# Initial zeroing of PSUM banks 4 and 7 on the Vector engine, and its ordering, in the paged decode attention block ("cache")

A Trainium2 kernel in raw Bass, reviewed for correctness before it was run.

## The reference

~~~python
import math, functools
import jax, jax.numpy as jnp
from jax import lax
import numpy as np
D_MODEL = 1024
BATCH = 1
SEQ = 256
DEPTH = 1
DEC_BATCH = 8
DEC_SEQ = 8
PAST_LEN = 2048
PAGE_SIZE = 128
N_META = 16
HEAD_DIM = 64
A_WIDTH = D_MODEL // 2
A_HEADS = A_WIDTH // HEAD_DIM
B_WIDTH = D_MODEL // 2
B_HEADS = B_WIDTH // HEAD_DIM
W_LORA = 64
A_LORA = 64
G_LORA = 128
A_PROJ = 3 * A_WIDTH + W_LORA + A_LORA + G_LORA
B_PROJ = 3 * B_WIDTH + B_HEADS
P_TOTAL = A_PROJ + B_PROJ + 2 * D_MODEL
N_GROUPS = 4
EXP_PER_GROUP = 8
N_EXPERTS = N_GROUPS * EXP_PER_GROUP
TOP_K_IN_GROUP = 2
EXPERT_FF = D_MODEL // 4
Q_BLOCK = 128
RMS_EPS = 1e-6
GN_EPS = 64e-5
NEG_INF = -1e30
kernel_name = 'rwkv7_fox_gated_hier_moe_step'
def rms_norm(x, w):
    xf = x.astype(jnp.float32)
    y = xf * lax.rsqrt(jnp.mean(xf * xf, axis=-1, keepdims=True) + RMS_EPS)
    return (y * w.astype(jnp.float32)).astype(x.dtype)
def rwkv_scan(s0, r, w, k, v, kk, a):
    tm = lambda u: jnp.moveaxis(u.astype(jnp.float32), 1, 0)
    xs = (tm(r), tm(w), tm(k), tm(v), tm(kk), tm(kk * a))
    def step(s, inp):
        r_t, w_t, k_t, v_t, kk_t, b_t = inp
        sa = jnp.einsum('bhvk,bhk->bhv', s, kk_t)
        s = s * w_t[:, :, None, :] - sa[..., None] * b_t[:, :, None, :] + v_t[..., None] * k_t[:, :, None, :]
        return s, jnp.einsum('bhvk,bhk->bhv', s, r_t)
    s_fin, o = lax.scan(step, s0.astype(jnp.float32), xs)
    return s_fin, jnp.moveaxis(o, 0, 1)
def rwkv_branch(za, shift0, s0, p):
    b, t, _ = za.shape
    za_prev = jnp.concatenate([shift0[:, None, :].astype(za.dtype), za[:, :-1]], axis=1)
    zs = za + (za_prev - za) * p['mu']
    i1, i2, i3 = A_WIDTH, 2 * A_WIDTH, 3 * A_WIDTH
    i4 = i3 + W_LORA
    i5 = i4 + A_LORA
    r, k, v = zs[..., :i1], zs[..., i1:i2], zs[..., i2:i3]
    wl, al, gl = zs[..., i3:i4], zs[..., i4:i5], zs[..., i5:]
    log_w = -math.exp(-0.5) * jax.nn.sigmoid((p['w0'] + jnp.tanh(wl) @ p['w2']).astype(jnp.float32))
    a = jax.nn.sigmoid((p['a0'] + al @ p['a2']).astype(jnp.float32))
    g = (jax.nn.sigmoid(gl) @ p['g2']).astype(jnp.float32)
    heads = lambda u: u.astype(jnp.float32).reshape(b, t, A_HEADS, HEAD_DIM)
    kk = heads(k * p['k_k'])
    kk = kk * lax.rsqrt(jnp.maximum(jnp.sum(kk * kk, axis=-1, keepdims=True), 1e-24))
    k_mod = k.astype(jnp.float32) * (1.0 + (a - 1.0) * p['k_a'].astype(jnp.float32))
    rh, kh, vh, ah, wh = heads(r), heads(k_mod), heads(v), heads(a), jnp.exp(heads(log_w))
    s_fin, o = rwkv_scan(s0, rh, wh, kh, vh, kk, ah)
    mean = jnp.mean(o, axis=-1, keepdims=True)
    var = jnp.mean(jnp.square(o - mean), axis=-1, keepdims=True)
    o = (o - mean) * lax.rsqrt(var + GN_EPS)
    o = o * p['lnx_w'].astype(jnp.float32).reshape(A_HEADS, HEAD_DIM) + p['lnx_b'].astype(jnp.float32).reshape(A_HEADS, HEAD_DIM)
    bonus = jnp.sum(rh * kh * p['r_k'].astype(jnp.float32), axis=-1, keepdims=True) * vh
    out = ((o + bonus).reshape(b, t, A_WIDTH) * g).astype(za.dtype)
    return out, s_fin, za[:, -1]
def fox_features(zb, f_bias, q_norm, k_norm):
    b, t, _ = zb.shape
    heads = lambda u: u.reshape(b, t, B_HEADS, HEAD_DIM)
    q = rms_norm(heads(zb[..., :B_WIDTH]), q_norm)
    k = rms_norm(heads(zb[..., B_WIDTH:2 * B_WIDTH]), k_norm)
    v = heads(zb[..., 2 * B_WIDTH:3 * B_WIDTH])
    log_f = jax.nn.log_sigmoid((zb[..., 3 * B_WIDTH:] + f_bias).astype(jnp.float32))
    return q, k, v, log_f
def fox_attend(q, c_q, pos_q, k, v, c_k, pos_k):
    s = jnp.einsum('bqhd,bkhd->bhqk', q.astype(jnp.float32), k.astype(jnp.float32)) * (HEAD_DIM ** -0.5)
    s = s + jnp.swapaxes(c_q, 1, 2)[:, :, :, None] - jnp.swapaxes(c_k, 1, 2)[:, :, None, :]
    s = jnp.where(pos_k[None, :] <= pos_q[:, None], s, NEG_INF)
    pr = jax.nn.softmax(s, axis=-1)
    return jnp.einsum('bhqk,bkhd->bqhd', pr, v.astype(jnp.float32))
def fox_prompt(q, k, v, log_f):
    b, L = q.shape[0], q.shape[1]
    c = jnp.cumsum(log_f, axis=1)
    pos = jnp.arange(L)
    o_meta = fox_attend(q[:, :N_META], c[:, :N_META], pos[:N_META],
                        k[:, :N_META], v[:, :N_META], c[:, :N_META], pos[:N_META])
    n_blk = (L - N_META) // Q_BLOCK
    def one_block(i):
        start = N_META + i * Q_BLOCK
        qb = lax.dynamic_slice_in_dim(q, start, Q_BLOCK, axis=1)
        cb = lax.dynamic_slice_in_dim(c, start, Q_BLOCK, axis=1)
        return fox_attend(qb, cb, start + jnp.arange(Q_BLOCK), k, v, c, pos)
    o_blk = lax.map(one_block, jnp.arange(n_blk))
    o_real = jnp.moveaxis(o_blk, 0, 1).reshape(b, n_blk * Q_BLOCK, B_HEADS, HEAD_DIM)
    return jnp.concatenate([o_meta, o_real], axis=1)
def fox_sample(q, k, v, log_f, k_past, v_past, lf_past):
    past, t = k_past.shape[1], q.shape[1]
    lf_past = lf_past.astype(jnp.float32)
    r_past = lax.cumsum(lf_past, axis=1, reverse=True) - lf_past
    c_new = jnp.cumsum(log_f, axis=1)
    keys = jnp.concatenate([k_past, k.astype(k_past.dtype)], axis=1)
    vals = jnp.concatenate([v_past, v.astype(v_past.dtype)], axis=1)
    c_k = jnp.concatenate([-r_past, c_new], axis=1)
    return fox_attend(q, c_new, past + jnp.arange(t), keys, vals, c_k, jnp.arange(past + t))
def token_mixer(h, shift0, s0, attend, p):
    xn = rms_norm(h, p['ln1'])
    z = xn @ p['w_in']
    c1 = A_PROJ
    c2 = c1 + B_PROJ
    c3 = c2 + D_MODEL
    za, zb, ga, gb = z[..., :c1], z[..., c1:c2], z[..., c2:c3], z[..., c3:]
    oa, s_new, shift_new = rwkv_branch(za, shift0, s0, p)
    q, k, v, log_f = fox_features(zb, p['f_bias'], p['q_norm'], p['k_norm'])
    ob = attend(q, k, v, log_f)
    b, t, _ = h.shape
    ob = ob.reshape(b, t, B_WIDTH).astype(h.dtype)
    merged = jax.nn.sigmoid(ga) * (oa @ p['proj_a']) + jax.nn.sigmoid(gb) * (ob @ p['proj_b'])
    return (merged @ p['w_out']).astype(h.dtype), (k, v, log_f, s_new, shift_new)
def hier_moe(x, router_grp, router_exp, w1, w3, w2):
    shp = x.shape
    xt = x.reshape(-1, D_MODEL)
    n_tok = xt.shape[0]
    grp_prob = jax.nn.softmax((xt @ router_grp).astype(jnp.float32), axis=-1)
    gp, gi = lax.top_k(grp_prob, 1)
    exp_logits = (xt @ router_exp).astype(jnp.float32).reshape(n_tok, N_GROUPS, EXP_PER_GROUP)
    sel = jnp.take_along_axis(exp_logits, gi[:, :, None], axis=1)[:, 0]
    ev, ei = lax.top_k(sel, TOP_K_IN_GROUP)
    ew = jax.nn.softmax(ev, axis=-1) * gp
    eid = gi * EXP_PER_GROUP + ei
    combine = jnp.sum(jax.nn.one_hot(eid, N_EXPERTS, dtype=jnp.float32) * ew[..., None], axis=1)
    y = jnp.zeros((n_tok, D_MODEL), jnp.float32)
    for e in range(N_EXPERTS):
        hid = jax.nn.silu(xt @ w1[e]) * (xt @ w3[e])
        y = y + combine[:, e:e + 1] * (hid @ w2[e]).astype(jnp.float32)
    return y.astype(x.dtype).reshape(shp)
def setup_inputs(seed: int = 0) -> dict:
    key = jax.random.key(seed)
    keys = list(jax.random.split(key, 48))
    f32 = jnp.float32
    def nrm(shape, scale):
        return jax.random.normal(keys.pop(), shape, f32) * scale
    def gain(shape):
        return 1.0 + nrm(shape, 0.02)
    n_pages = PAST_LEN // PAGE_SIZE
    n_used = DEC_BATCH * n_pages
    n_phys = n_used + max(1, n_used // 4)
    f_center = jnp.linspace(1.0, 4.0, B_HEADS).astype(f32)
    inp = {}
    inp['x_prompt'] = nrm((BATCH, SEQ, D_MODEL), 1.0)
    inp['x_sample'] = nrm((DEC_BATCH, DEC_SEQ, D_MODEL), 1.0)
    inp['cache_k'] = nrm((DEPTH, n_phys, PAGE_SIZE, B_HEADS, HEAD_DIM), 1.0)
    inp['cache_v'] = nrm((DEPTH, n_phys, PAGE_SIZE, B_HEADS, HEAD_DIM), 1.0)
    inp['cache_logf'] = jax.nn.log_sigmoid(f_center + nrm((DEPTH, n_phys, PAGE_SIZE, B_HEADS), 1.0))
    inp['state_rwkv'] = nrm((DEPTH, DEC_BATCH, A_HEADS, HEAD_DIM, HEAD_DIM), 0.3)
    inp['state_shift'] = nrm((DEPTH, DEC_BATCH, A_PROJ), 1.0)
    inp['page_table'] = jax.random.permutation(keys.pop(), n_phys)[:n_used].reshape(DEC_BATCH, n_pages).astype(jnp.int32)
    inp['meta_tokens'] = nrm((N_META, D_MODEL), 1.0)
    inp['ln1_w'] = gain((DEPTH, D_MODEL))
    inp['w_in'] = nrm((DEPTH, D_MODEL, P_TOTAL), D_MODEL ** -0.5)
    inp['rwkv_mu'] = jax.random.uniform(keys.pop(), (DEPTH, A_PROJ), f32)
    inp['rwkv_w0'] = nrm((DEPTH, A_WIDTH), 0.5)
    inp['rwkv_w2'] = nrm((DEPTH, W_LORA, A_WIDTH), 0.5 * W_LORA ** -0.5)
    inp['rwkv_a0'] = nrm((DEPTH, A_WIDTH), 0.1)
    inp['rwkv_a2'] = nrm((DEPTH, A_LORA, A_WIDTH), 0.5 * A_LORA ** -0.5)
    inp['rwkv_g2'] = nrm((DEPTH, G_LORA, A_WIDTH), G_LORA ** -0.5)
    inp['rwkv_k_k'] = 0.85 + nrm((DEPTH, A_WIDTH), 0.05)
    inp['rwkv_k_a'] = 1.0 + nrm((DEPTH, A_WIDTH), 0.05)
    inp['rwkv_r_k'] = nrm((DEPTH, A_HEADS, HEAD_DIM), 0.1)
    inp['rwkv_lnx_w'] = gain((DEPTH, A_WIDTH))
    inp['rwkv_lnx_b'] = nrm((DEPTH, A_WIDTH), 0.02)
    inp['fox_q_norm'] = gain((DEPTH, HEAD_DIM))
    inp['fox_k_norm'] = gain((DEPTH, HEAD_DIM))
    inp['fox_f_bias'] = f_center + nrm((DEPTH, B_HEADS), 0.05)
    inp['proj_a'] = nrm((DEPTH, A_WIDTH, D_MODEL), A_WIDTH ** -0.5)
    inp['proj_b'] = nrm((DEPTH, B_WIDTH, D_MODEL), B_WIDTH ** -0.5)
    inp['w_out'] = nrm((DEPTH, D_MODEL, D_MODEL), D_MODEL ** -0.5)
    inp['ln2_w'] = gain((DEPTH, D_MODEL))
    inp['router_grp'] = nrm((DEPTH, D_MODEL, N_GROUPS), D_MODEL ** -0.5)
    inp['router_exp'] = nrm((DEPTH, D_MODEL, N_EXPERTS), D_MODEL ** -0.5)
    inp['exp_w1'] = nrm((DEPTH, N_EXPERTS, D_MODEL, EXPERT_FF), D_MODEL ** -0.5)
    inp['exp_w3'] = nrm((DEPTH, N_EXPERTS, D_MODEL, EXPERT_FF), D_MODEL ** -0.5)
    inp['exp_w2'] = nrm((DEPTH, N_EXPERTS, EXPERT_FF, D_MODEL), EXPERT_FF ** -0.5)
    inp['ln_f'] = gain((D_MODEL,))
    return inp
def reference(x_prompt, x_sample, cache_k, cache_v, cache_logf, state_rwkv, state_shift, page_table,
              meta_tokens, ln1_w, w_in, rwkv_mu, rwkv_w0, rwkv_w2, rwkv_a0, rwkv_a2, rwkv_g2,
              rwkv_k_k, rwkv_k_a, rwkv_r_k, rwkv_lnx_w, rwkv_lnx_b, fox_q_norm, fox_k_norm, fox_f_bias,
              proj_a, proj_b, w_out, ln2_w, router_grp, router_exp, exp_w1, exp_w3, exp_w2, ln_f):
    b_p = x_prompt.shape[0]
    b_s = x_sample.shape[0]
    n_pages = page_table.shape[1]
    past = n_pages * PAGE_SIZE
    meta = jnp.broadcast_to(meta_tokens[None].astype(x_prompt.dtype), (b_p, N_META, D_MODEL))
    hp = jnp.concatenate([meta, x_prompt], axis=1)
    hs = x_sample
    out_p = ([], [], [], [], [])
    out_s = ([], [], [], [], [])
    for l in range(DEPTH):
        p = {'ln1': ln1_w[l], 'w_in': w_in[l], 'mu': rwkv_mu[l], 'w0': rwkv_w0[l], 'w2': rwkv_w2[l],
             'a0': rwkv_a0[l], 'a2': rwkv_a2[l], 'g2': rwkv_g2[l], 'k_k': rwkv_k_k[l], 'k_a': rwkv_k_a[l],
             'r_k': rwkv_r_k[l], 'lnx_w': rwkv_lnx_w[l], 'lnx_b': rwkv_lnx_b[l], 'q_norm': fox_q_norm[l],
             'k_norm': fox_k_norm[l], 'f_bias': fox_f_bias[l], 'proj_a': proj_a[l], 'proj_b': proj_b[l],
             'w_out': w_out[l]}
        shift0 = jnp.zeros((b_p, A_PROJ), hp.dtype)
        s0 = jnp.zeros((b_p, A_HEADS, HEAD_DIM, HEAD_DIM), jnp.float32)
        mix_p, st_p = token_mixer(hp, shift0, s0, fox_prompt, p)
        hp = hp + mix_p
        k_past = cache_k[l][page_table].reshape(b_s, past, B_HEADS, HEAD_DIM)
        v_past = cache_v[l][page_table].reshape(b_s, past, B_HEADS, HEAD_DIM)
        lf_past = cache_logf[l][page_table].reshape(b_s, past, B_HEADS)
        attend_s = functools.partial(fox_sample, k_past=k_past, v_past=v_past, lf_past=lf_past)
        mix_s, st_s = token_mixer(hs, state_shift[l], state_rwkv[l], attend_s, p)
        hs = hs + mix_s
        for lst, arr in zip(out_p, st_p):
            lst.append(arr)
        for lst, arr in zip(out_s, st_s):
            lst.append(arr)
        if l == DEPTH - 1:
            hp = hp[:, N_META:]
        hp = hp + hier_moe(rms_norm(hp, ln2_w[l]), router_grp[l], router_exp[l], exp_w1[l], exp_w3[l], exp_w2[l])
        hs = hs + hier_moe(rms_norm(hs, ln2_w[l]), router_grp[l], router_exp[l], exp_w1[l], exp_w3[l], exp_w2[l])
    y_prompt = rms_norm(hp, ln_f)
    y_sample = rms_norm(hs, ln_f)
    k_p, v_p, lf_p, rw_p, sh_p = (jnp.stack(a, axis=0) for a in out_p)
    k_s, v_s, lf_s, rw_s, sh_s = (jnp.stack(a, axis=0) for a in out_s)
    return (y_prompt, y_sample, k_p, v_p, lf_p, rw_p, sh_p, k_s, v_s, lf_s, rw_s, sh_s)
_drawn_inputs = setup_inputs
def setup_inputs(seed=0):
    import zlib
    import numpy as np
    out = dict(_drawn_inputs(seed))
    spreads = {}
    factors = {'rwkv_k_k': 17.218,
     'rwkv_lnx_w': 8.0,
     'rwkv_lnx_b': 16.571,
     'fox_q_norm': 33.203,
     'ln_f': 7.503,
     'ln2_w': 4.8}
    for name, (base, spread) in spreads.items():
        noise = np.random.default_rng([zlib.crc32(name.encode()), seed]).standard_normal(out[name].shape)
        drawn = base * np.exp(spread * noise) if base else spread * noise
        out[name] = __import__('jax').numpy.asarray(drawn.astype(out[name].dtype))
    for name, factor in factors.items():
        out[name] = (out[name] * factor).astype(out[name].dtype)
    return out
~~~

## The kernel before

This version failed with a data race:

~~~text
PsumBankConflict: PSUM bank conflict (core 0): PE WRITE(bank7) and the earlier DVE WRITE(bank7) both use PSUM bank 7, partitions 0-31, and nothing orders them: the earlier instruction is DVE instruction #596 and engine PE is only synchronized with DVE instructions through #595. Two engines may not access one 2048-byte PSUM bank within the same 32-partition quadrant at the same time, reads included and whether or not their bytes overlap (here partitions 0-127 on DVE and 0-31 on PE): the bank is one single-ported RAM per partition and the hardware does not arbitrate. On trn2 the NEFF runs to completion and NRT reports TRAINIUM_NC_ERROR_TYPE_PSUM_COLLISION (NRT_EXEC_COMPLETED_WITH_ERR, code 1004), a colliding read can return corrupted data and a colliding Activation or DVE write is mostly dropped; measured for every pairing of a PE write, an Activation read or write and a DVE read or write in one block, clean across quadrants and across banks. Order the two with a semaphore wait, or put them on different banks. (neuron-cc's scheduler fences such pairs, in a pass concourse does not run; Tile serializes the accesses to each PSUM bank.)
Prior Instruction I-5907 : DVE Memset out=[dt.float32@bank7_set:[[512, 128], [1, 128]]] mode=Const constant=0  update:S[cache_dve]++1
[cut]
~~~

Parts that the change does not touch are left out, as marked.

~~~python
import math
import concourse.bass as bass
from concourse import mybir
from contextlib import ExitStack
DM, SEQ, NMETA, HD = 1024, 256, 16, 64
DB, DS = 8, 8
PAGE, NPAGES = 128, 16
AW = BW = DM // 2
NH = AW // HD
NPAIR = NH // 2
LORA, GL = 64, 128
AP_ = 3 * AW + 2 * LORA + GL
NG, EPG, FF = 4, 8, 256
NE = NG * EPG
LP = NMETA + SEQ
NS = DB * DS
T = LP + NS
P = 128
KT = DM // P
ROWS = [P, P, T - 2 * P]
NT = len(ROWS)
ATILES = AP_ // P
ZC = 1 + LP + DB * (1 + DS)
TW = NT * P
CH = 16
NCH = LP // CH
DECAY = math.exp(-0.5)
RMS_EPS, GN_EPS, NEG = 1e-6, 64e-5, -1e30
SLOTS, SLOT = 8, 2048
CAP = 32
QE = P // CAP
NQD = NE // QE
MAXOV = 2 * (T - NMETA) // (CAP + 1)
MU, W0, A0, KK, KA, RK, LNW, LNB = (0, ATILES, ATILES + 4, ATILES + 8, ATILES + 12, ATILES + 16,
                                    ATILES + 20, ATILES + 24)
NPRM = ATILES + 28
# ... lines 37 to 62 left out
def build(nc, A, O):
    f32, i32 = mybir.dt.float32, mybir.dt.int32
    ALU, ACT, AX = mybir.AluOpType, mybir.ActivationFunctionType, mybir.AxisListType
# ... lines 66 to 68 left out
    def S(name):
        if name not in sems:
            sems[name] = nc.alloc_semaphore(name=name)
# ... lines 72 to 76 left out
    with ctx:
        NF = 53000
        arena = ctx.enter_context(nc.sbuf_tensor("arena", [P, NF], f32))
        pt_row = ctx.enter_context(nc.sbuf_tensor("pt_row", [1, DB * NPAGES], i32))
        pt_col = ctx.enter_context(nc.sbuf_tensor("pt_col", [P, 1], i32))
        bank = [ctx.enter_context(nc.psum_tensor(f"bank{i}", [P, 512], f32)) for i in range(8)]
# ... lines 83 to 474 left out
        NQ, NK = [P, P, NMETA], [P, 2 * P, LP]
        cases = [(e, i) for e in range(2) for i in range(NT)]
        C = len(cases)
# ... lines 478 to 593 left out
        AL, BE, KA_, RH, VV = range(5)
# ... lines 595 to 1115 left out
        NVX = 3
        vslot = slot[4:8] + [sp5(SLOT) for _ in range(NVX)]
        NV = len(vslot)
# ... lines 1119 to 1123 left out
            s = k % NV
            return (first_fill[4 + s] if s < 4 else 0) + 64 * (k // NV + 1)
        cache_fills = [kneed(DB - 1, s) for s in range(4)]
        cache_fills += [vneed(max(k for k in range(4 * DB) if k % NV == s)) for s in range(4)]
        def page_load(eng, dst, src, page, sem):
            eng.dma_start(dst, src[bass.ds(page, 1)].rearrange("a p n -> (a p) n")).then_inc(sem, 16)
        def page_part(s, n):
            return s[:, n * BW:(n + 1) * BW]
        with nc.Block("cache") as block:
            @block.sync
            def _(sp):
                sp.dma_start(vnew[:, 0, :], A_vs[0]).then_inc(S("vnew_in"), 16)
                for b in range(1, DB):
                    if b >= 2:
                        sp.wait_ge(S("att_ps"), b - 1)
                    sp.dma_start(vnew[:, b % 2, :], A_vs[b]).then_inc(S("vnew_in"), 16)
                    pages = []
                    for m in range(4):
                        pages += [sp.value_load(pt_row[0:1, b * NPAGES + 4 * m + n:b * NPAGES + 4 * m + n + 1])
                                  for n in range(4)]
                        sp.wait_ge(S("kT_done"), 4 * (b - 1) + m + 1)
                        for n in range(4):
                            page_load(sp, page_part(slot[m], n), A["ck"], pages[4 * m + n], full[m])
                    for m in (0, 3):
                        k = 4 * b + m
                        if k >= NV:
                            sp.wait_ge(S("pv_ps"), k - NV + 1)
                        for n in range(4):
                            page_load(sp, page_part(vslot[k % NV], n), A["cv"], pages[4 * m + n], vfull[k % NV])
                for n in range(4):
                    sp.wait_ge(S("kT_done"), 4 * (DB - 1) + n + 1)
                    sp.dma_start(slot[n], merge_load(n)).then_inc(full[n], 16)
                for n in range(4, SLOTS):
                    sp.wait_ge(S("pv_ps"), max(k for k in range(4 * DB) if k % NV == n - 4) + 1)
                    sp.dma_start(slot[n], merge_load(n)).then_inc(full[n], 16)
            @block.gpsimd
            def _(pool):
                ch = Chain(pool, S("cache_pool"))
                nc.gpsimd.indirect_dma_start(lfg, None, A["clf"], bass.IndirectOffsetOnAxis(ap=pt_col[:, 0:1], axis=0))\
                    .then_inc(S("lfg_in"), 16)
                ch(nc.gpsimd.memset(tri_key, 1.0))
                ch(nc.gpsimd.affine_select(out=tri_key, in_=tri_key, compare_op=ALU.is_gt, fill=0.0, base=0,
                                           pattern=[[-1, P]], channel_multiplier=1))
                ch(nc.gpsimd.memset(rsuf[:, DB * NPAGES * NH:], 0.0))
                pool.sem_inc(S("tri_ready"), 1)
                ch(nc.gpsimd.memset(qs, 0.0))
                pool.sem_inc(S("qs_zero"), 1)
                ch(nc.gpsimd.memset(hsel, 0.0))
                ch(nc.gpsimd.tensor_tensor(hs8, ident[:, 0:NH], ident[:, 32:32 + NH], add))
                for i in (2, 3):
                    ch(nc.gpsimd.tensor_tensor(hs8, hs8, ident[:, 32 * i:32 * i + NH], add))
                ch(nc.gpsimd.tensor_copy(hsel[:, :, 0:2 * DS].rearrange("p g (e q) -> p g e q", e=2),
                                         bc(hs8.rearrange("p (g e) -> p g e", e=2), 3, DS)))
                pool.sem_inc(S("hsel_ready"), 1)
            @block.tensor
            def _(pe):
                pe.wait_ge(S("lfg_in"), 16)
                lv = lfg.rearrange("p (k h) -> p k h", h=NH)
                for h in range(NH):
                    mm = nc.tensor.transpose(bank[h // 4][:, (h % 4) * P:(h % 4 + 1) * P], lv[:, :, h], ident)
                    if h % 4 == 3:
                        mm.then_inc(S("lfT_ps"), 1)
                for s in range(4):
                    for i in range(4):
                        mm = nc.tensor.matmul(bank[4 + s][32 * i:32 * i + 32, :], ident[:, 32 * s:32 * s + 32],
                                              q_all.rearrange("p b g c -> p (b g c)"), start=True, stop=True)
                    mm.then_inc(S("qs_ps"), 1)
                pe.wait_ge(S("tri_ready"), 1)
                pe.wait_ge(S("later_ready"), 1)
                for q in range(2):
                    nc.tensor.matmul(bank[2 + q][:, :], tri_key, lfT[:, 4 * q:4 * q + 4, :].rearrange("p h n -> p (h n)"),
                                     start=True, stop=False)
                    nc.tensor.matmul(bank[2 + q][:, :], ones, later[:, 4 * q:4 * q + 4, :].rearrange("p h n -> p (h n)"),
                                     start=False, stop=True).then_inc(S("rsuf_ps"), 1)
                def scores(b):
                    if b == 0:
                        pe.wait_ge(S("rsuf_sb"), 2)
                        pe.wait_ge(S("qs_sb"), 4)
                        pe.wait_ge(S("hsel_ready"), 1)
                    pe.wait_ge(S("kT_done"), 4 * b + 4)
                    for t in range(4):
                        e, d2 = divmod(t, 2)
                        for g in range(NPAIR):
                            j = 4 * g + 2 * e + d2
                            for i in range(4):
                                r = slice(32 * i, 32 * i + 32)
                                nc.tensor.matmul(bank[i][32 * g:32 * g + 32, :], qs[r, b, j, :], kT[r, j, :],
                                                 start=(t == 0), stop=False)
                    pe.wait_ge(S("rsT_done"), b + 1)
                    for g in range(NPAIR):
                        for i in range(4):
                            r = slice(32 * i, 32 * i + NH)
                            mm = nc.tensor.matmul(bank[i][32 * g:32 * g + 32, :], hsel[r, g, :], rsT[r, b % 2, :],
                                                  start=False, stop=True)
                    mm.then_inc(S("sco_ps"), 1)
                    if b:
                        pe.wait_ge(S("pn_sb"), b)
                    else:
                        pe.wait_ge(S("o_zero"), 1)
                    for g in range(NPAIR):
                        nc.tensor.matmul(bank[4][32 * g:32 * g + 2 * DS, 0:DS], q_all[:, b, g, :],
                                         knT[:, g, b * DS:(b + 1) * DS], start=True, stop=False)
                    for g in range(NPAIR):
                        mm = nc.tensor.matmul(bank[4][32 * g:32 * g + 2 * DS, 0:DS],
                                              newmask[:, b, 2 * g:2 * g + 2, :].rearrange("p h q -> p (h q)"),
                                              ident[0:DS, 0:DS], start=False, stop=True)
                    mm.then_inc(S("scn_ps"), 1)
                def turn_probs(b):
                    pe.wait_ge(S("exp_done"), 5 * b + 5)
                    for n in range(NPAGES):
                        mm = nc.tensor.matmul(bank[5 + n // 8][:, (n % 8) * NH * DS:(n % 8 + 1) * NH * DS],
                                              pp[:, n, :], valid,
                                              start=True, stop=True)
                        if n % 8 == 7:
                            mm.then_inc(S("pT_ps"), 1)
                    nc.tensor.matmul(bank[4][0:DS, 64:64 + NH * DS], pn, valid, start=True, stop=True)\
                        .then_inc(S("pn_ps"), 1)
                def weigh(b):
                    pe.wait_ge(S("pT_sb"), 2 * b + 2)
                    for n in range(NPAGES):
                        k = 4 * b + n // 4
                        if n % 4 == 0:
                            pe.wait_ge(vfull[k % NV], vneed(k))
                        for g in range(NPAIR):
                            mm = nc.tensor.matmul(bank[7][32 * g:32 * g + 2 * DS, 0:P],
                                                  pT[:, n, 2 * DS * g:2 * DS * (g + 1)],
                                                  page_part(vslot[k % NV], n % 4)[:, g * P:(g + 1) * P],
                                                  start=(n == 0), stop=False)
                        if n % 4 == 3:
                            mm.then_inc(S("pv_ps"), 1)
                    pe.wait_ge(S("pn_sb"), b + 1)
                    pe.wait_ge(S("vnew_in"), 16 * (b + 1))
                    for g in range(NPAIR):
                        mm = nc.tensor.matmul(bank[7][32 * g:32 * g + 2 * DS, 0:P], pTn[:, 2 * DS * g:2 * DS * (g + 1)],
                                              vnew[:, b % 2, g * P:(g + 1) * P], start=False, stop=True)
                    mm.then_inc(S("att_ps"), 1)
                def turn_out(b):
                    pe.wait_ge(S("o_sb"), b + 1)
                    if b:
                        pe.wait_ge(S("ob_out"), b)
                    nc.tensor.matmul(bank[7][:, P:P + NH * DS], osb, valid, start=True, stop=True)\
                        .then_inc(S("oT_ps"), 1)
                scores(0)
                for b in range(DB):
                    turn_probs(b)
                    if b < DB - 1:
                        scores(b + 1)
                    weigh(b)
                    turn_out(b)
            @block.scalar
            def _(act):
                for q in range(2):
                    act.wait_ge(S("lfT_ps"), q + 1)
                    nc.scalar.activation(lfT[:, 4 * q:4 * q + 4, :], bank[q][:, :].rearrange("p (h n) -> p h n", h=4),
                                         ACT.Copy).then_inc(S("lfT_sb"), 1)
                act.wait_ge(S("qs_zero"), 1)
                for s in range(4):
                    act.wait_ge(S("qs_ps"), s + 1)
                    nc.scalar.activation(qs.rearrange("p b (g s) c -> p b g s c", s=4)[:, :, :, s, 0:2 * DS],
                                         bank[4 + s][:, :].rearrange("p (b g c) -> p b g c", b=DB, g=NPAIR),
                                         ACT.Copy).then_inc(S("qs_sb"), 1)
                rv = rsuf[:, 0:DB * NPAGES * NH].rearrange("p (n h) -> p h n", h=NH)
                for q in range(2):
                    act.wait_ge(S("rsuf_ps"), q + 1)
                    nc.scalar.activation(rv[:, 4 * q:4 * q + 4, :], bank[2 + q][:, :].rearrange("p (h n) -> p h n", h=4),
                                         ACT.Copy).then_inc(S("rsuf_sb"), 1)
                for b in range(DB):
                    act.wait_ge(S("nm_ready"), b + 1)
                    if b:
                        act.wait_ge(S("sums_used"), b)
                        act.wait_ge(S("pn_ps"), b)
                    for i in range(5):
                        src, dst = ((bank[i][:, :].rearrange("p (n k) -> p n k", k=32), pp[:, :, 32 * i:32 * i + 32])
                                    if i < 4 else (bank[4][:, 0:DS], pn))
                        nc.scalar.activation(dst, src, ACT.Exp, bias=nm[:, 0:1], accum_out=sums[:, i:i + 1])\
                            .then_inc(S("exp_done"), 1)
                    act.wait_ge(S("pT_ps"), 2 * b + 1)
                    nc.scalar.activation(pT[:, 0:8, :].rearrange("p n c -> p (n c)"), bank[5][:, :], ACT.Copy)\
                        .then_inc(S("pT_sb"), 1)
                    if b < DB - 1:
                        for m in (1, 2):
                            k = 4 * (b + 1) + m
                            pages = [act.value_load(pt_row[0:1, 4 * k + n:4 * k + n + 1]) for n in range(4)]
                            if k >= NV:
                                act.wait_ge(S("pv_ps"), k - NV + 1)
                            for n in range(4):
                                page_load(act, page_part(vslot[k % NV], n), A["cv"], pages[n], vfull[k % NV])
            @block.vector
            def _(dve):
                ch = Chain(dve, S("cache_dve"))
                def turn_keys(b, m):
                    dve.wait_ge(full[m], kneed(b, m))
                    if b and m == 0:
                        dve.wait_ge(S("sco_ps"), b)
                    nc.vector.transpose(kT[:, :, 128 * m:128 * m + 128].rearrange("p j (n k) -> p n j k", n=4),
                                        slot[m].rearrange("p (n j k) -> p n j k", n=4, k=32)).then_inc(S("kT_done"), 1)
                def turn_bias(b):
                    src = bass.AP(rsuf.tensor, rsuf.offset + b * NPAGES * NH, [rsuf.ap[0], [NH, NPAGES], [1, 32]])
                    nc.vector.transpose(rsT[:, b % 2, :].rearrange("p (n k) -> p n k", k=32), src)\
                        .then_inc(S("rsT_done"), 1)
                ch(nc.vector.memset(bank[7][:, 0:P], 0.0))
                for m in (0, 1):
                    turn_keys(0, m)
                lt = later.rearrange("p h (b n) -> p (h b) n", n=NPAGES)
                lf_ = lfT.rearrange("p h (b n) -> p (h b) n", n=NPAGES)
                ch(nc.vector.memset(lt[:, :, NPAGES - 1], 0.0))
                dve.wait_ge(S("lfT_sb"), 2)
                for n in range(NPAGES - 2, -1, -1):
                    ch(nc.vector.tensor_tensor(lt[:, :, n], lt[:, :, n + 1], lf_[:, :, n + 1], add))
                dve.sem_inc(S("later_ready"), 1)
                for m in (2, 3):
                    turn_keys(0, m)
                dve.wait_ge(S("qs_sb"), 1)
                ch(nc.vector.memset(bank[4][:, 0:DS], 0.0))
                dve.sem_inc(S("o_zero"), 1)
                dve.wait_ge(S("rsuf_sb"), 2)
                dve.wait_ge(S("tri_ready"), 1)
                turn_bias(0)
                def scale_out(b):
                    dve.wait_ge(S("att_ps"), b + 1)
                    nc.vector.tensor_scalar(osb, bank[7][:, 0:P], rs[:, b % 2:b % 2 + 1], None, mult)\
                        .then_inc(S("o_sb"), 1)
                def keep_out(b):
                    dve.wait_ge(S("oT_ps"), b + 1)
                    for e in range(2):
                        r = slice(e * HD, (e + 1) * HD)
                        o = nc.vector.tensor_copy(obT[r, :, LP + b * DS:LP + (b + 1) * DS],
                                                  bank[7][r, P:P + NH * DS].rearrange("p (g e q) -> p g e q",
                                                                                      g=NPAIR, e=2)[:, :, e, :])
                        if e == 0:
                            ch(o)
                    ch(o)
                    dve.sem_inc(S("ob_out"), 1)
                for b in range(DB):
                    dve.wait_ge(S("sco_ps"), b + 1)
                    dve.wait_ge(S("scn_ps"), b + 1)
                    for i in range(5):
                        ch(nc.vector.tensor_reduce(mx[:, i:i + 1], bank[i][:, :] if i < 4 else bank[4][:, 0:DS],
                                                   AX.X, vmax))
                    ch(nc.vector.tensor_reduce(nm, mx, AX.X, vmax))
                    nc.vector.tensor_scalar(nm, nm, -1.0, None, mult).then_inc(S("nm_ready"), 1)
                    if b:
                        scale_out(b - 1)
                    if b < DB - 1:
                        turn_keys(b + 1, 0)
                        turn_keys(b + 1, 1)
                    if b:
                        keep_out(b - 1)
                    dve.wait_ge(S("exp_done"), 5 * b + 5)
                    ch(nc.vector.tensor_reduce(rs[:, b % 2:b % 2 + 1], sums, AX.X, add))
                    dve.sem_inc(S("sums_used"), 1)
                    ch(nc.vector.reciprocal(rs[:, b % 2:b % 2 + 1], rs[:, b % 2:b % 2 + 1]))
                    dve.wait_ge(S("pT_ps"), 2 * b + 2)
                    nc.vector.tensor_copy(pT[:, 8:16, :].rearrange("p n c -> p (n c)"), bank[6][:, :])\
                        .then_inc(S("pT_sb"), 1)
                    dve.wait_ge(S("pn_ps"), b + 1)
                    nc.vector.tensor_copy(pTn, bank[4][0:DS, 64:64 + NH * DS]).then_inc(S("pn_sb"), 1)
                    if b < DB - 1:
                        turn_keys(b + 1, 2)
                        turn_keys(b + 1, 3)
                        turn_bias(b + 1)
                scale_out(DB - 1)
                keep_out(DB - 1)
        retire()
        sp6 = Space(arena, base + ATILES * ZC + NPAIR * T, NF)
        h2 = sp6(NT, DM)
        mark6 = sp6.at
        mT = sp6(KT, T)
        xt6 = sp6(NT, DM)
        sga, sgb, tga, tgb = (sp6(2, T) for _ in range(4))
        mfills = cache_fills
        ND = DM // P
        WO = 12
        with nc.Block("merge") as block:
            @block.sync
            def _(sp):
                sp.dma_start(xt6[0:NMETA, 0, :], A["meta"]).then_inc(S("xr_in"), 16)
                sp.dma_start(xt6[NMETA:P, 0, :], A["xp"][0:P - NMETA, :]).then_inc(S("xr_in"), 16)
                sp.dma_start(xt6[:, 1, :], A["xp"][P - NMETA:2 * P - NMETA, :]).then_inc(S("xr_in"), 16)
                sp.dma_start(xt6[0:NMETA, 2, :], A["xp"][2 * P - NMETA:SEQ, :]).then_inc(S("xr_in"), 16)
                sp.dma_start(xt6[NMETA:ROWS[2], 2, :], A["xs"]).then_inc(S("xr_in"), 16)
                for n in range(SLOTS, WO + 4):
                    dd, part = divmod(n - SLOTS, 3)
                    sp.wait_ge(S("mg_ps"), 8 * dd + (2, 6, 8)[part])
                    sp.dma_start(slot[n % SLOTS], merge_load(n)).then_inc(full[n % SLOTS], 16)
                for j in range(QE):
                    dd, part = divmod(SLOTS + j, 3)
                    sp.wait_ge(S("mg_ps"), 8 * dd + (2, 6, 8)[part])
                    expert_load(sp, 0, 0, j)
            @block.tensor
            def _(pe):
                def have(n):
                    pe.wait_ge(full[n % SLOTS], mfills[n % SLOTS] + 16 * (n // SLOTS + 1))
                for d in range(ND):
                    b0 = 4 * (d % 2)
                    n = 3 * (d // 2) + d % 2
                    have(n)
                    if d >= 2:
                        pe.wait_ge(S("sgm_sb"), 2 * (d - 2) + 2)
                        pe.wait_ge(S("tg_sb"), 2 * (d - 2) + 2)
                    w = slot[n % SLOTS].rearrange("p (k a n) -> p k a n", k=KT, a=2)
                    for a in range(2):
                        for k in range(KT):
                            mm = nc.tensor.matmul(bank[b0 + a][:, 0:T], w[:, k, a, :], xnT[:, k, :],
                                                  start=(k == 0), stop=(k == KT - 1))
                        mm.then_inc(S("mg_ps"), 1)
                    n = 3 * (d // 2) + 2
                    have(n)
                    w = slot[n % SLOTS].rearrange("p (d a k n) -> p d a k n", d=2, a=2, k=4)
                    for a, src in enumerate((gate, obT)):
                        for k in range(4):
                            mm = nc.tensor.matmul(bank[b0 + 2 + a][:, 0:T], w[:, d % 2, a, k, :], src[:, k, :],
                                                  start=(k == 0), stop=(k == 3))
                        mm.then_inc(S("mg_ps"), 1)
                pe.wait_ge(S("m_ready"), ND)
                for k in range(KT):
                    n = WO + k // 2
                    if k % 2 == 0:
                        have(n)
                    w = slot[n % SLOTS].rearrange("p (k n) -> p k n", k=2)
                    for i, r in enumerate(ROWS):
                        for half in range(2):
                            mm = nc.tensor.matmul(bank[2 * i + half][0:r, :], mT[:, k, i * P:i * P + r],
                                                  w[:, k % 2, half * 512:(half + 1) * 512],
                                                  start=(k == 0), stop=(k == KT - 1))
                            if k == KT - 1:
                                mm.then_inc(S("ho_ps"), 1)
            @block.scalar
            def _(act):
                for d in range(ND):
                    b0 = 4 * (d % 2)
                    if d >= 2:
                        act.wait_ge(S("tg_sb"), 2 * (d - 2) + 2)
                    for a, sgx in enumerate((sga, sgb)):
                        act.wait_ge(S("mg_ps"), 4 * d + a + 1)
                        nc.scalar.activation(sgx[:, d % 2, :], bank[b0 + a][:, 0:T], ACT.Sigmoid)\
                            .then_inc(S("sgm_sb"), 1)
            @block.gpsimd
            def _(pool):
                for d in range(ND):
                    pool.wait_ge(S("tg_sb"), 2 * d + 2)
                    nc.gpsimd.tensor_tensor(mT[:, d, :], tga[:, d % 2, :], tgb[:, d % 2, :], add)\
                        .then_inc(S("m_ready"), 1)
            @block.vector
            def _(dve):
                for d in range(ND):
                    b0 = 4 * (d % 2)
                    if d >= 2:
                        dve.wait_ge(S("m_ready"), d - 1)
                    for a, (sgx, tgx) in enumerate(((sga, tga), (sgb, tgb))):
                        dve.wait_ge(S("sgm_sb"), 2 * d + a + 1)
                        dve.wait_ge(S("mg_ps"), 4 * d + 2 + a + 1)
                        nc.vector.tensor_tensor(tgx[:, d % 2, :], bank[b0 + 2 + a][:, 0:T], sgx[:, d % 2, :], mult)\
                            .then_inc(S("tg_sb"), 1)
                dve.wait_ge(S("xr_in"), 80)
                for i, r in enumerate(ROWS):
                    for half in range(2):
                        c = slice(half * 512, (half + 1) * 512)
                        dve.wait_ge(S("ho_ps"), 2 * i + half + 1)
                        nc.vector.tensor_tensor(h2[0:r, i, c], bank[2 * i + half][0:r, :], xt6[0:r, i, c], add)
        retire()
        sp7 = Space(arena, mark6, tail)
        x2 = sp7(NT, DM)
        x2T = xnT
        lnb2 = sp7(DM)
        wr = sp7(KT, NG + NE)
        lg = sp7(NT, NG + NE)
        desc = sp7(EPG)
        iot = sp7(P)
        tokmask = sp7(NT)
        ohg, w4, eg = (sp7(NT, NG) for _ in range(3))
        el = sp7(NT, NG, EPG)
        sel, sel2, w8, oh1, oh2, cw = (sp7(NT, EPG) for _ in range(6))
        gm, gs, gp, m1, m2, wm, e12, wa, wb, dtmp = (sp7(NT) for _ in range(10))
        pick1, pick2, pick, wexp, posm, dov = (sp7(NT, NG, EPG) for _ in range(6))
        dest = sp7(2, NT)
        tot, novf, novt, pbi, one32 = (sp7(NE) for _ in range(5))
        gop = sp7(MAXOV)
        gcmp = sp7(MAXOV, NE)
        mark7 = sp7.at
        ss, ms, rt, rstd = (small[:, i * NT:(i + 1) * NT] for i in range(4))
        jk = sp7(NT, DM)
        np_i = ctx.enter_context(nc.sbuf_tensor("np_i", [1, 1], i32))
        gop_i = ctx.enter_context(nc.sbuf_tensor("gop_i", [1, MAXOV], i32))
        with nc.Block("route") as block:
            @block.sync
            def _(sp):
                sp.dma_start(lnb2, ln_row[1, :].partition_broadcast(P)).then_inc(S("ln2_in"), 16)
                sp.dma_start(wr, A["w_r"]).then_inc(S("wr_in"), 16)
                for part in (1, 2):
                    for j in range(QE):
                        expert_load(sp, 0, part, j)
            @block.gpsimd
            def _(pool):
                ch = Chain(pool, S("route_pool"))
                for i in range(8):
                    ch(nc.gpsimd.memset(desc[:, i:i + 1], float(EPG - i)))
                ch(nc.gpsimd.iota(iot, pattern=[[1, P]], base=0, channel_multiplier=0,
                                  allow_small_or_imprecise_dtypes=True))
                ch(nc.gpsimd.memset(one32, 1.0))
                ch(nc.gpsimd.memset(tokmask, 1.0))
                for pat, b, m in (([[P, NT]], -NMETA, 1), ([[-P, NT]], T - 1, -1)):
                    ch(nc.gpsimd.affine_select(out=tokmask, in_=tokmask, compare_op=ALU.is_ge, fill=0.0, base=b,
                                               pattern=pat, channel_multiplier=m))
                pool.sem_inc(S("rconst"), 1)
            @block.scalar
            def _(act):
                act.wait_ge(S("rz"), 1)
                for i, n in enumerate(ROWS):
                    nc.scalar.activation(jk[0:n, i, :], h2[0:n, i, :], ACT.Square,
                                         accum_out=ss[0:n, i:i + 1]).then_inc(S("ss2"), 1)
                act.wait_ge(S("ms2"), 1)
                nc.scalar.activation(rt, ms, ACT.Sqrt).then_inc(S("rt2"), 1)
                for i, n in enumerate(ROWS):
                    act.wait_ge(S("x2T_ps"), 2 * i + 2)
# ... lines 1539 to 1546 left out
            def _(pe):
# ... lines 1548 to 1558 left out
                E_ = NG + NE
# ... lines 1560 to 1575 left out
            def _(dve):
                ch = Chain(dve, S("route_dve"))
                TT, TS, STT, TR = (nc.vector.tensor_tensor, nc.vector.tensor_scalar, nc.vector.scalar_tensor_tensor,
# ... lines 1579 to 1679 left out
        OVQ = 3
# ... lines 1681 to 1967 left out
def kernel(**inputs):
# ... lines 1969 to 2011 left out
    for n, a in arrays.items():
        a = _np.ascontiguousarray(a)
        maps["in_" + n] = a
        A[n] = nc.dram_tensor("in_" + n, a.shape, _mybir.dt.from_np(a.dtype), kind="ExternalInput").ap()
    for n, s in outs.items():
        O[n] = nc.dram_tensor("out_" + n, s, _mybir.dt.float32, kind="ExternalOutput").ap()
    A["cn_dram"] = nc.dram_tensor("cn_dram", (NS, NH), _mybir.dt.float32, kind="Internal").ap()
# ... lines 2019 to 2028 left out
~~~

## The change

Only 16 rows of each 32-row quadrant of bank 4 (scores against the new keys) and bank 7 (attention output) are written by the per-sequence matmuls, while the Vector and Scalar engines read all 128 rows. Both regions are therefore zeroed once before the loop over sequences. The change puts the two memsets side by side, after the Scalar engine has emptied all four banks used to replicate the queries (`qs_sb` at 4). One `o_zero` increment then releases the Tensor engine to both banks.

~~~diff
--- before.py
+++ after.py
@@ -1320,9 +1320,8 @@
                 def turn_bias(b):
                     src = bass.AP(rsuf.tensor, rsuf.offset + b * NPAGES * NH, [rsuf.ap[0], [NH, NPAGES], [1, 32]])
                     nc.vector.transpose(rsT[:, b % 2, :].rearrange("p (n k) -> p n k", k=32), src)\
                         .then_inc(S("rsT_done"), 1)
-                ch(nc.vector.memset(bank[7][:, 0:P], 0.0))
                 for m in (0, 1):
                     turn_keys(0, m)
                 lt = later.rearrange("p h (b n) -> p (h b) n", n=NPAGES)
                 lf_ = lfT.rearrange("p h (b n) -> p (h b) n", n=NPAGES)
@@ -1332,10 +1331,11 @@
                     ch(nc.vector.tensor_tensor(lt[:, :, n], lt[:, :, n + 1], lf_[:, :, n + 1], add))
                 dve.sem_inc(S("later_ready"), 1)
                 for m in (2, 3):
                     turn_keys(0, m)
-                dve.wait_ge(S("qs_sb"), 1)
+                dve.wait_ge(S("qs_sb"), 4)
                 ch(nc.vector.memset(bank[4][:, 0:DS], 0.0))
+                ch(nc.vector.memset(bank[7][:, 0:P], 0.0))
                 dve.sem_inc(S("o_zero"), 1)
                 dve.wait_ge(S("rsuf_sb"), 2)
                 dve.wait_ge(S("tri_ready"), 1)
                 turn_bias(0)
~~~

## The check

The check is the build for the chip, then a run in the instruction-level simulator with its race detector on. The run must end, and the outputs must be finite and agree with the reference within bounds. The ways it can end:

A. it passes
B. a data race: two accesses to the same memory (SBUF, PSUM or DRAM) that nothing orders, a PSUM bank conflict among them
C. a semaphore race: a wait that different increments can meet, or an increment or clear that is not ordered with a wait and can change what the wait sees
D. deadlock or hang: instructions wait on each other for ever, whether the build finds the cycle, the simulator stops, or the run times out
E. NaN or inf turns up in an output or on the way
F. wrong values: finite, but they differ from the reference by more than the check allows
G. a read of memory that was never written or still holds another tile's data, or an access out of bounds
H. the build refuses the kernel: no space, an operand or instruction that the hardware rules do not allow, or a check of the builder such as low-precision accumulation
I. the chip stops the program with an error

## The review, before the run

**The reported conflict.** At the start of the block PE writes `bank[4 + s][32 * i:32 * i + 32, :]` for s = 0..3, so bank 7 belongs to the query replication. The old memset of bank 7 ran with no order against it.

The memset now follows `dve.wait_ge(S("qs_sb"), 4)`. ACT makes the fourth `qs_sb` increment after reading bank 7, and that read waits for `qs_ps` 4, which the last PE write of bank 7 raises. So the PE write, the ACT read and the DVE memset are in order.

In the other direction, both memsets go through `ch(...)` before `dve.sem_inc(S("o_zero"), 1)`. PE waits for `o_zero` in `scores(0)` before its first loop write to bank 4. `weigh(0)`, the next writer of bank 7, comes later in PE's program. `Chain` is not shown. The pool code also relies on it waiting for completion, as in `ch(memset(qs))` followed by `sem_inc(qs_zero)`.

**Deadlock from the stronger wait.** `qs_sb` 4 needs `qs_ps` 4, `lfT_ps` 2 and `qs_zero`. PE issues the replication before it waits for `later_ready`, and DVE raises `later_ready` before the new wait. The pool waits for nothing from DVE. There is no cycle.

**Bank 7 in the loop.**
- `scale_out(b)` reads after `att_ps` b+1, and `turn_out(b)` writes after `o_sb` b+1.
- `keep_out(b)` reads after `oT_ps` b+1.
- `weigh(b+1)` waits for `pT_sb` 2b+4. That count needs DVE's copy in trip b+1, which follows `keep_out(b)` and its chained completion.
- The `start=True` in `turn_out` clears bits across the bank, but the `weigh` group has already stopped.

**Bank 4.** DVE's reduction precedes `nm_ready`, ACT's exp follows it, and the `pn` matmul waits for `exp_done` 5b+5. `scores(b+1)` waits for `pn_sb` b+1. Rows 16–31 keep the memset zeros in columns 0..7, since `pn` lands in columns 64..127.

**Banks 0–3.** `scores(b+1)` comes after `turn_probs(b)`, which waited for all five exps. Row tile i writes only bank i.

**Banks 5 and 6.** They are rewritten after `weigh(b)`, which waited for both evacuations. The first use follows `qs_sb` 4.

**Loop progress.** `scores(b+1)` needs `kT_done` 4b+8. DVE trip b supplies it after `turn_probs(b)`, which is earlier on PE. `turn_out(b)` needs `scale_out(b)` in trip b+1, whose scores were issued before `weigh(b)`. The last trip is handled after the loop.

**V slots.** With NV = 7, fill k waits for `pv_ps` k-6. ACT's largest wait in trip b is 4b, already met by `weigh(b-1)`. SP's is 4b-3, and K(b) is loaded before it. The final fills, k = 28..31, map to slots 0..3 and match `cache_fills`.

**SBUF reuse.** `kT` waits for `sco_ps`. `pp`, `pn`, `sums`, `pT`, `pTn` and `osb` each have a wait or PE program order between the last read and the next write. The `rsuf` tail read by `turn_bias(7)` is zeroed before `tri_ready`.

**Numerics.** Block-transposed keys use j = 4g+2e+d2, which matches the query layout 4g+s. The strict suffix sum matches `r_past`. The `c_q` term cancels in the softmax. Surplus rows give finite values, which `valid` should drop.

**Least trusted place.** `vnew_in` is shared by two loads that can be in flight together, since b = 0 and b = 1 are issued with no wait between. PE waits for 16 and then 32. The Trainium skill's "DMA: Bandwidth & Descriptors" page warns that increments of two such DMAs can mix and satisfy the lower count early. On the chip this may be a weakness. Both loads come from one queue, long before `weigh(0)`, and the change leaves them alone, so a report here is possible but not the likeliest result. The rest of the loop also lies beyond the point where the previous run stopped.

A 0.77, B 0.07, C 0.06, D 0.02, E 0.01, F 0.04, G 0.01, H 0.01, I 0.01

Forecast: A

## The result

The version failed with a semaphore race.

~~~text
SemaphoreRace: PE (I-4180) waits for semaphore $118 vnew_in >= 16, which can be met by SP (I-2936) (incremented it to 16) and also by SP (I-2937) (incremented it to 32): on hardware the wait may pass after either.
~~~

## The repair

A later version passed the same check. Against the failing version:

~~~diff
--- before.py
+++ after.py
@@ -1126,23 +1126,23 @@
         cache_fills = [kneed(DB - 1, s) for s in range(4)]
         cache_fills += [vneed(max(k for k in range(4 * DB) if k % NV == s)) for s in range(4)]
         def page_load(eng, dst, src, page, sem):
             eng.dma_start(dst, src[bass.ds(page, 1)].rearrange("a p n -> (a p) n")).then_inc(sem, 16)
         def page_part(s, n):
             return s[:, n * BW:(n + 1) * BW]
         with nc.Block("cache") as block:
             @block.sync
             def _(sp):
-                sp.dma_start(vnew[:, 0, :], A_vs[0]).then_inc(S("vnew_in"), 16)
+                sp.dma_start(vnew[:, 0, :], A_vs[0]).then_inc(S("vnew_in0"), 16)
                 for b in range(1, DB):
                     if b >= 2:
                         sp.wait_ge(S("att_ps"), b - 1)
-                    sp.dma_start(vnew[:, b % 2, :], A_vs[b]).then_inc(S("vnew_in"), 16)
+                    sp.dma_start(vnew[:, b % 2, :], A_vs[b]).then_inc(S(f"vnew_in{b % 2}"), 16)
                     pages = []
                     for m in range(4):
                         pages += [sp.value_load(pt_row[0:1, b * NPAGES + 4 * m + n:b * NPAGES + 4 * m + n + 1])
                                   for n in range(4)]
                         sp.wait_ge(S("kT_done"), 4 * (b - 1) + m + 1)
                         for n in range(4):
                             page_load(sp, page_part(slot[m], n), A["ck"], pages[4 * m + n], full[m])
                     for m in (0, 3):
                         k = 4 * b + m
@@ -1246,19 +1246,19 @@
                             pe.wait_ge(vfull[k % NV], vneed(k))
                         for g in range(NPAIR):
                             mm = nc.tensor.matmul(bank[7][32 * g:32 * g + 2 * DS, 0:P],
                                                   pT[:, n, 2 * DS * g:2 * DS * (g + 1)],
                                                   page_part(vslot[k % NV], n % 4)[:, g * P:(g + 1) * P],
                                                   start=(n == 0), stop=False)
                         if n % 4 == 3:
                             mm.then_inc(S("pv_ps"), 1)
                     pe.wait_ge(S("pn_sb"), b + 1)
-                    pe.wait_ge(S("vnew_in"), 16 * (b + 1))
+                    pe.wait_ge(S(f"vnew_in{b % 2}"), 16 * (b // 2 + 1))
                     for g in range(NPAIR):
                         mm = nc.tensor.matmul(bank[7][32 * g:32 * g + 2 * DS, 0:P], pTn[:, 2 * DS * g:2 * DS * (g + 1)],
                                               vnew[:, b % 2, g * P:(g + 1) * P], start=False, stop=True)
                     mm.then_inc(S("att_ps"), 1)
                 def turn_out(b):
                     pe.wait_ge(S("o_sb"), b + 1)
                     if b:
                         pe.wait_ge(S("ob_out"), b)
                     nc.tensor.matmul(bank[7][:, P:P + NH * DS], osb, valid, start=True, stop=True)\
~~~

## Which parts matter

Each of these was run through the same check:

- only the part of the repair at lines 1135 to 1135 (from `sp.dma_start(vnew[:, 0, :], A_vs[0]).then_inc(S("vnew_in"), 16)`) of the failing version: deadlocked ("DeadlockException: Deadlock detected! / simulate(): machine quiescent with 24 timeline(s) still parked — deadlock: /   core 0 I-5397: parked on DeviceAcquire { device: Engine { engine: PE, component: WAIT_STAGE }, role: OTHER, parts: DeviceParts { mask: 65535, mode: 0 } }")
- only the part of the repair at lines 1139 to 1139 (from `sp.dma_start(vnew[:, b % 2, :], A_vs[b]).then_inc(S("vnew_in"), 16)`) of the failing version: deadlocked ("DeadlockException: Deadlock detected! / simulate(): machine quiescent with 23 timeline(s) still parked — deadlock: /   core 0 I-3192: parked on SemWait { wait: SyncWait { sync_type: semaphore, id: 122, ant_name: Some("att_ps"), wait_mode: sem_ge_imm, wait_value: Some(2), wait_reg: None }, receive_overhead_ns: 0 }")
- only the part of the repair at lines 1255 to 1255 (from `pe.wait_ge(S("vnew_in"), 16 * (b + 1))`) of the failing version: deadlocked ("DeadlockException: Deadlock detected! / simulate(): machine quiescent with 42 timeline(s) still parked — deadlock: /   core 0 I-3064: parked on SemWait { wait: SyncWait { sync_type: semaphore, id: 121, ant_name: Some("att_ps"), wait_mode: sem_ge_imm, wait_value: Some(1), wait_reg: None }, receive_overhead_ns: 0 }")
- the repair without its part at lines 1135 to 1135 (from `sp.dma_start(vnew[:, 0, :], A_vs[0]).then_inc(S("vnew_in"), 16)`) of the failing version: deadlocked ("DeadlockException: Deadlock detected! / simulate(): machine quiescent with 42 timeline(s) still parked — deadlock: /   core 0 I-3064: parked on SemWait { wait: SyncWait { sync_type: semaphore, id: 122, ant_name: Some("att_ps"), wait_mode: sem_ge_imm, wait_value: Some(1), wait_reg: None }, receive_overhead_ns: 0 }")
- the repair without its part at lines 1139 to 1139 (from `sp.dma_start(vnew[:, b % 2, :], A_vs[b]).then_inc(S("vnew_in"), 16)`) of the failing version: deadlocked ("DeadlockException: Deadlock detected! / simulate(): machine quiescent with 23 timeline(s) still parked — deadlock: /   core 0 I-3192: parked on SemWait { wait: SyncWait { sync_type: semaphore, id: 122, ant_name: Some("att_ps"), wait_mode: sem_ge_imm, wait_value: Some(2), wait_reg: None }, receive_overhead_ns: 0 }")
- the repair without its part at lines 1255 to 1255 (from `pe.wait_ge(S("vnew_in"), 16 * (b + 1))`) of the failing version: deadlocked ("DeadlockException: Deadlock detected! / simulate(): machine quiescent with 42 timeline(s) still parked — deadlock: /   core 0 I-3064: parked on SemWait { wait: SyncWait { sync_type: semaphore, id: 122, ant_name: Some("att_ps"), wait_mode: sem_ge_imm, wait_value: Some(1), wait_reg: None }, receive_overhead_ns: 0 }")

## Why

**The fault.** Three lines cause it. SP issues `sp.dma_start(vnew[:, 0, :], A_vs[0]).then_inc(S("vnew_in"), 16)`. It then enters `for b in range(1, DB):`. At b = 1 the guard `if b >= 2:` skips the wait, so `sp.dma_start(vnew[:, b % 2, :], A_vs[b]).then_inc(S("vnew_in"), 16)` follows at once. Both loads can be in flight on one counter.

PE waits with `pe.wait_ge(S("vnew_in"), 16 * (b + 1))`, which is 16 only in `weigh(0)`. The first load is counted to 16 and the second to 32. These are the two SP instructions in the message, I-2936 "incremented it to 16" and I-2937 "incremented it to 32". Nothing makes PE consume 16 before the second load may add to the count, so the value 16 does not show that `vnew[:, 0, :]` has landed.

The pattern does not end with the first pair. For b >= 2, SP waits for `att_ps` b-1, which `weigh(b - 2)` raises. That shows load b-2 was consumed; the `vnew_in` wait for load b-1 stands only in `weigh(b - 1)`. By the code, load b is issued ahead of the `vnew_in` wait for load b-1 in every later trip too. The message names only the first pair.

**The repair.** It gives each half of `vnew` its own semaphore, `vnew_in0` and `vnew_in1`. Load b and its predecessor on the same semaphore, load b-2, are now ordered:
- PE waits for load b-2 in `weigh(b - 2)`.
- The matmuls after that wait raise `att_ps` to b-1.
- SP waits for that value before it issues load b.

One load per semaphore is in flight. The waits `16 * (b // 2 + 1)` run 16, 32, 48, 64 on each semaphore and match its four loads. This is a cure: each wait value can be met by one load only.

**The parts.** All three lines are needed together; each partial run deadlocked. In SP's code the `att_ps` wait stands before load b. In PE's code the `vnew_in` wait stands before the matmul that raises `att_ps`.
- Only line 1139: load 0 satisfies `weigh(0)`, and `weigh(1)` waits for 32 on a counter that stays at 16. SP, at b = 3, waits for `att_ps` 2, as the tool prints.
- Only line 1255, or the repair without it: PE waits on a name that nothing increments. SP, at b = 2, waits for `att_ps` 1.
- Without line 1135: `vnew_in0` gets its first increment from load 2, which stands behind `att_ps` 1, which `weigh(0)` must raise.
- Without line 1139: `vnew_in1` is never raised, so `weigh(1)` stops and SP waits for `att_ps` 2.
- Only line 1135: seven loads give 112, while `weigh(7)` wants 128. The printed line, PE's WAIT_STAGE, fits this but does not name the semaphore.

These deadlocks come from renaming one side of a pair. They show that producers and waiter must change together.

**What is unrelated.** The moved memsets and the `qs_sb` wait of 4 play no part. The `vnew_in` lines were already in the version before. The repair leaves the memset change in place and that version passed, so the bank 7 conflict was closed.

**Not settled.** No run shows whether the value 16 was ever reached with `vnew[:, 0, :]` still incomplete.

## On a chip

Two DMAs in flight on one semaphore can do harm. The Trainium skill's "DMA: Bandwidth & Descriptors" page says that two DMAs in flight on one semaphore can fill each other's count, and reports stale data from this on trn2. Here both first loads are issued long before `weigh(0)`, and PE has by then waited, through `kT_done`, for K loads issued behind them on the same queue, so wrong data is unlikely; no chip run is shown.

## The review in hindsight

The review named the cause and chose another letter. Its least trusted place was `vnew_in`, "shared by two loads that can be in flight together", with the right page behind it. Then it wrote: "Both loads come from one queue, long before `weigh(0)`, and the change leaves them alone, so a report here is possible but not the likeliest result."

Each of the three reasons fails. One queue does not order completions, by the same page. A long distance in time is not a semaphore order. Lines that a change leaves alone are no safer for that when no earlier run got past them. The earlier conflict was on PE's write to bank 7, partitions 0-31, which is the query replication, far ahead of `weigh(0)`.

Letter C was defined as "a wait that different increments can meet". The absent wait at b = 1 and the threshold 16 meet that definition exactly, so the finding called for C rather than 0.06.

The review also limited the doubt to b = 0 and b = 1. Reading `att_ps` b-1 against load b-1 would have shown that load b is issued ahead of the `vnew_in` wait for load b-1 in every trip. The trace of the changed lines (banks 4 and 7, `qs_sb`, `o_zero`) was sound.

## What to carry to other kernels

For every semaphore raised by DMAs, ask at each wait which later DMA may already have been issued. If a double buffer keeps two loads in flight, give each half its own semaphore and count waits per half. One queue or a long distance in the program does not order two completions. After a fix that lets a run go further, examine untouched code beyond the old stopping point as if it were new. When splitting a semaphore, change all increments and all waits together, or the counts may no longer meet.
